# A change to a kernel

A Trainium2 kernel in raw Bass. Each change is traced through the code before it is run; then its result is given, and at the end why.

## The inputs

From the reference program:

~~~python
D_MODEL = 1024
BATCH = 1
SEQ = 1024
DEPTH = 2
HEAD_DIM = 64
ROPE_THETA = 500000.0
ROT_DIM = HEAD_DIM // 4
GRID_W = 64
EPS = 1e-6
NEG_INF = -1e30
QBLK = 128
A_HEADS = 3 * D_MODEL // (4 * HEAD_DIM)
A_WIDTH = A_HEADS * HEAD_DIM
A_PATTERNS = ((128, 1), (512, 4), (2048, 16))
B_GROUP_DIM = 64
B_GROUPS = D_MODEL // (4 * B_GROUP_DIM)
B_WIDTH = B_GROUPS * B_GROUP_DIM
B_CHUNK = 128
EVEN_IN = 3 * A_WIDTH + 2 * B_WIDTH
C_HEADS = D_MODEL // (2 * HEAD_DIM)
C_Q_RANK = D_MODEL // 4
C_KV_RANK = D_MODEL // 8
C_NOPE = HEAD_DIM
C_ROPE = HEAD_DIM // 2
C_V = HEAD_DIM
D_HEADS = D_MODEL // (2 * HEAD_DIM)
D_KV_HEADS = 2
D_GROUP = D_HEADS // D_KV_HEADS
D_THETA = 10000.0
ODD_IN = C_Q_RANK + C_KV_RANK + C_ROPE + (D_HEADS + 2 * D_KV_HEADS) * HEAD_DIM
N_EXPERTS = 16
EC_FACTOR = 2
EXPERT_FF = 512
DEPTH_2 = 1
CTX_LEN = 256
ATTN_WIDTH = D_MODEL // 2
N_Q_HEADS = ATTN_WIDTH // HEAD_DIM
N_KV_HEADS = N_Q_HEADS // 4
Q_PER_KV = N_Q_HEADS // N_KV_HEADS
WINDOW = 128
def setup_inputs(seed=0):
    out = dict(first_inputs(seed))
    for name, value in second_inputs(seed + 1).items():
        if name != "x":
            out[name + "_2"] = value
    return out
def setup_inputs(seed=0):
    import zlib
    import numpy as np
    out = dict(_drawn_inputs(seed))
    spreads = {}
    factors = {'norm_mix': 3.118,
     'even_gmlp_norm': 4.011,
     'even_b_spatial': 4.119,
     'odd_cq_norm': 8.0,
     'odd_ckv_norm': 8.0,
     'odd_dq_norm': 8.0,
     'odd_dk_norm': 8.0,
     'final_norm': 2.789,
     'ctx_2': 4.941,
     'norm1_g_2': 3.662,
     'sink_2': 8.0,
     'decay_w0_2': 3.373,
     'decay_w2_2': 3.79,
     'k_k_2': 64.0,
     'lnx_w_2': 64.0,
     'lnx_b_2': 200.0,
     'norm2_g_2': 8.0}
    for name, (base, spread) in spreads.items():
        noise = np.random.default_rng([zlib.crc32(name.encode()), seed]).standard_normal(out[name].shape)
        drawn = base * np.exp(spread * noise) if base else spread * noise
        out[name] = jnp.asarray(drawn.astype(out[name].dtype))
    for name, factor in factors.items():
        out[name] = (out[name] * factor).astype(out[name].dtype)
    return out
~~~

## The kernel

This version passes the check below. Parts that the changes do not touch are left out, as marked.

~~~python
from contextlib import contextmanager
import numpy as np
import concourse.bass as bass
from concourse import mybir
F32 = mybir.dt.float32
F32R = mybir.dt.float32r
U32 = mybir.dt.uint32
BF16 = mybir.dt.bfloat16
ALU = mybir.AluOpType
ACT = mybir.ActivationFunctionType
AX = mybir.AxisListType
P = 128
D = 1024
S = 1024
# ... lines 15 to 27 left out
T_ALL = CTX + S
# ... lines 29 to 36 left out
    def __init__(self, q, pieces, v, bias, out, col=0, width=1024, head=0, fresh=False, stacked=None):
        self.q, self.pieces, self.v, self.bias, self.out = q, pieces, v, bias, out
        self.col, self.width, self.head, self.fresh, self.stacked = col, width, head, fresh, stacked
# ... lines 40 to 47 left out
STAGES = [0]
@contextmanager
def stage(nc, *names):
    STAGES[0] += 1
    sems = [nc.alloc_semaphore(f"{n}_s{STAGES[0]}") for n in names]
    with nc.Block(no_gpsimd_drain=True) as block:
        yield (block, *sems)
    nc.clear_and_free_semaphores(sems)
    nc.all_engine_barrier()
class Chip:
    def __init__(self, nc, dram):
        self.nc, self.dram, self.n = nc, dram, 0
        self.psum = nc.alloc_psum_tensor("psum", [P, 8, BANK], F32)
    def at(self, name, kb, shape, dt=F32):
        self.n += 1
        nbytes = int(np.prod(shape[1:])) * (2 if dt == BF16 else 4)
        assert ARENA + kb * KB + nbytes <= 229344, (name, kb, shape)
        return self.nc.alloc_sbuf_tensor_at(f"{name}_{self.n}", shape, dt, offset=ARENA + int(kb * KB))
# ... lines 66 to 74 left out
def norm_rows(c, src, dst, tiles, gain, scr, source=None, result=None, columns=None):
# ... lines 76 to 123 left out
def transposes(c, groups, loads=()):
    nc, ps = c.nc, c.psum
# ... lines 126 to 167 left out
def rows_to_cols(c, rows, cols, tiles, chunks, col0=0, scale=None, shift=None, loads=()):
# ... lines 169 to 177 left out
def cols_in_parts(c, rows, cols, tiles, chunks, turned=None, scale=None, shift=None, loads=(), by_class=()):
    ps = c.psum
# ... lines 180 to 239 left out
    nc, ps = c.nc, c.psum
    on_act, act_evacuate, dve_evacuate = evacuate
    before = {u: sum(1 for v in range(u) if on_act(v) == on_act(u)) for u in range(len(units))}
# ... lines 243 to 279 left out
    def __init__(self, c, src, gain, kb, ring, tiles=TILES, source=None, first=None):
        self.src, self.gain, self.ring, self.source, self.first = src, gain, ring, source, first
# ... lines 282 to 285 left out
        self.rows = c.at("norm_rows", kb, [P, ring, D])
# ... lines 287 to 289 left out
    def __init__(self, c, src, kb, rows, cols, gain, columns=None, shift=None, kept=None, loads=()):
        self.src, self.rows, self.ring, self.cols = src, rows, rows.shape[1], cols
        self.gain, self.columns, self.shift, self.kept, self.loads = gain, columns, shift, kept, loads
# ... lines 293 to 302 left out
def project(c, cols, w_dram, spans, raw_kb, parts_kb, on_act, evacuate, kt=KT, tiles=TILES, rows=None, norm=None,
            scale=None, shift=None, turned=None, loads=(), store=None, tail=None, pool_first=None,
            dve_between=None, group_norms=(), stored_twice=False, dve_first=None, act_last=None):
    ps = c.psum
# ... lines 307 to 309 left out
    w_rows = w_dram.rearrange("(h k p) n -> h p k n", p=P, k=KP)
    pieces = len(spans) * hk
    kept_spans = len(spans) // 2 if stored_twice else len(spans)
    width = lambda n: spans[n // hk][1] - spans[n // hk][0]
# ... lines 314 to 321 left out
        bank = lambda g: 4 + g % 4 if g < 4 * hk else 6 + g % 2
    else:
        groups = kt * (tiles // quad)
        bank = lambda g: 4 + g % 4
# ... lines 326 to 353 left out
    with stage(c.nc, "weights_loaded_0", "weights_loaded_1", "high_ready", "low_ready", "unit_summed",
# ... lines 355 to 363 left out
        loaded = (l0, l1)
# ... lines 365 to 428 left out
        if pool_first is not None or (tail is not None and tail.parts):
            @block_.gpsimd
            def _(pool):
# ... lines 432 to 434 left out
                if tail is not None and tail.parts:
                    for t in range(tiles):
                        pool.wait_ge(tail_scaled, t + 1)
                        row = tail.rows[:, t % tail.ring]
# ... lines 439 to 622 left out
        def _(dve):
# ... lines 624 to 657 left out
            def scale_finished(t):
# ... lines 659 to 662 left out
                to, row, gains = tail.rows[:, t % tail.ring], tail.src[:, t], tail.gain_b[:]
                if tail.columns is not None:
                    to = to.rearrange("p (k q) -> p q k", k=tail.columns)
                    row, gains = (a.rearrange("p (q k) -> p q k", k=tail.columns) for a in (row, gains))
# ... lines 667 to 748 left out
def attention(c, works, scale, tiles_kb, extra_kb, width, sink=None, bias=None, loads=(), stores=(), dve_between=None):
    nc, ps = c.nc, c.psum
# ... lines 751 to 930 left out
def dilated_attention(c, qkT, vz, ag, bias, kb, stats_kb, loads, small, cond):
    nc, ps, dram = c.nc, c.psum, c.dram
# ... lines 933 to 964 left out
    rows = dram["h_scratch"]
    stats_at = lambda i: wide_st[:, i % 4, :, pair(i)]
    with stage(nc, "scores_ready", "scores_taken", "probs_ready", "ring_turned", "act_turned", "dve_turned", "weighted",
# ... lines 968 to 1016 left out
        def _(pe):
# ... lines 1018 to 1040 left out
            def turn(i):
                for u in (0, 1):
                    pe.wait_ge(probs_ready, 4 * i + 2 * u + 2)
                    bank = slot_free(place[i, u])
                    for a in (0, 1):
                        for ch in (0, 1):
                            col = (2 * a + ch) * P
# ... lines 1048 to 1199 left out
    nc, dram = c.nc, c.dram
# ... lines 1201 to 1243 left out
    ps = c.psum
# ... lines 1245 to 1272 left out
    def __init__(self, c, x, gain, kb, stats_kb, where=None):
# ... lines 1274 to 1285 left out
def out_and_residual(c, x, rows, rows_kb, w_dram, parts_kb, layer, router_kb, stats_kb, loads=()):
    dram = c.dram
# ... lines 1288 to 1299 left out
class Modulation:
# ... lines 1301 to 1304 left out
        self.rows = c.at("ada_rows", kb + 16 * self.SLOTS, [P, 2, BANK])
# ... lines 1306 to 1325 left out
        ps = self.c.psum
# ... lines 1327 to 1347 left out
    def on_scalar(self, act):
        for i in range(self.CHUNKS):
# ... lines 1350 to 1352 left out
            act.activation(self.rows[:, i % 2], self.c.psum[:, 4 + i % 2, :], ACT.Copy).then_inc(self.copied, 1)
# ... lines 1354 to 1364 left out
def experts(c, hT, wr, layer, ada_kb):
    nc, dram, ps = c.nc, c.dram, c.psum
# ... lines 1367 to 1382 left out
    RAW_SLOTS, PART_SLOTS = 6, 7
# ... lines 1384 to 1404 left out
    def load_piece(sp, n):
        slot = raw[:, n % RAW_SLOTS]
        if pieces[n][0] == "down":
            slot = slot.rearrange("p (k g) f -> p k (g f)", g=2)
        return sp.dma_start(slot, source(*pieces[n]))
    ada = Modulation(c, layer, ada_kb)
    with stage(nc, *ada.NAMES, "aff_cleared", "first_loaded", "pick_ready", "quarters_ready",
               "quarters_copied", "logits_ready", "max_off", "exp_ready", "aff_ready", "turned",
               "best_ready", "best_turned", "dve_step") as (
            block, *sems):
        ada.take(sems[:len(ada.NAMES)])
        (aff_cleared, first_loaded, pick_ready, quarters_ready, quarters_copied, logits_ready, max_off, exp_ready, aff_ready, turned,
         best_ready, best_turned, dve_step) = sems[len(ada.NAMES):]
# ... lines 1418 to 1431 left out
        def _(pe):
# ... lines 1433 to 1452 left out
            pe.transpose(ps[:, 3, 16:32], chosen[:, 1], c.ident[0:16, 0:16]).then_inc(best_turned, 1)
# ... lines 1454 to 1463 left out
        def _(dve):
# ... lines 1465 to 1472 left out
            dve.tensor_tensor(lg[:], flat, wide(sm[:, 0]), ALU.subtract).then_inc(max_off, 1)
# ... lines 1474 to 1496 left out
    with stage(nc, *[f"picked_{i}" for i in range(PICKS)], "picked_turned", "picked_high", "picked_low", "high_ready", "low_ready",
# ... lines 1498 to 1503 left out
        def _(sp):
            for n in range(RAW_SLOTS, len(pieces)):
                sp.wait_ge(low, n - RAW_SLOTS + 1)
                load_piece(sp, n).then_inc(loaded[n % RAW_SLOTS], 16)
# ... lines 1508 to 1579 left out
        def _(act):
# ... lines 1581 to 1604 left out
            for n in range(len(pieces) + AHEAD):
                if n == 2:
                    picked_hi(0)
                if n < len(pieces):
                    if n >= RAW_SLOTS:
                        act.wait_ge(loaded[n % RAW_SLOTS], 16 * (n // RAW_SLOTS))
                    if n >= PART_SLOTS:
                        act.wait_ge(used, n - PART_SLOTS + 1)
                    act.activation(part[:, n % PART_SLOTS, 0], raw[:, n % RAW_SLOTS], ACT.Copy).then_inc(high, 1)
                behind(n, gate_up_done, down_done)
        @block.vector
        def _(dve):
# ... lines 1617 to 1624 left out
            def picked_lo(e):
                for h in range(2):
                    dve.wait_ge(picked_high, 2 * e + h + 1)
                    lo, hi = (xT[:, i, 4 * h:4 * h + 4].rearrange("p a b -> p (a b)") for i in (1, 0))
                    dve.tensor_tensor(lo, ps[:, h, :], hi.bitcast(F32), ALU.subtract).then_inc(picked_low, 1)
            def down_done(e):
                if e + 1 < NE:
                    dve.wait_ge(act_high, e + 2)
                    lo, hi = (aT[:, i].rearrange("p a b -> p (a b)") for i in (1, 0))
                    dve.tensor_tensor(lo, ps[:, 4, :], hi.bitcast(F32), ALU.subtract).then_inc(act_low, 1)
            for n in range(len(pieces) + AHEAD):
                if n == 2:
                    picked_lo(0)
                if n < len(pieces):
                    dve.wait_ge(high, n + 1)
                    dve.tensor_tensor(part[:, n % PART_SLOTS, 1], raw[:, n % RAW_SLOTS],
                                      part[:, n % PART_SLOTS, 0].bitcast(F32), ALU.subtract).then_inc(low, 1)
                behind(n, gate_up_done, down_done)
def latent_heads(c, low, wq, wkv, qn, kn, qr, kr, vc):
    nc, ps = c.nc, c.psum
    lowT = c.at("latent_cols", 106, [P, 3, S])
    rows = c.at("c_q_rotated_rows", 157, [P, TILES, 256])
    tmp = [c.at("rope_tmp", 165 + 2 * i, [P, 4, 8, 16]) for i in range(4)]
    wide = rows[:].rearrange("p t (h e) -> p t h e", e=32)
    tok = lambda t: slice(t * P, (t + 1) * P)
# ... lines 1650 to 1659 left out
    at = {x: u for u, x in enumerate(units)}
    with stage(nc, "summed", "act_copied", "dve_copied", "high_ready", "rotated", "dve_step") as (
# ... lines 1662 to 1715 left out
        def _(act):
            for u, (kind, n, h) in enumerate(units):
                if kind in in_parts:
                    act.wait_ge(summed, u + 1)
                    src, high, _, _, _ = target(u)
                    act.activation(high, src, ACT.Copy).then_inc(high_ready, 1)
# ... lines 1722 to 1727 left out
        def _(dve):
            step = Step(dve, dve_step)
            for u, (kind, n, h) in enumerate(units):
                if kind in in_parts:
                    dve.wait_ge(high_ready, high_at(u))
                    _, _, src, high, to = target(u)
                    dve.tensor_tensor(to, src, high.bitcast(F32), ALU.subtract).then_inc(dve_copied, 1)
# ... lines 1735 to 1745 left out
    dram = c.dram
# ... lines 1747 to 1772 left out
        for at, h0, h1, tmp in ((3, 0, 8, q_tmp), (5, 8, 10, k_tmp)):
# ... lines 1774 to 1782 left out
        for kind, n in ((0, 256), (1, 128)):
# ... lines 1784 to 1841 left out
class Condition:
    def __init__(self, c):
        self.c = c
# ... lines 1845 to 1851 stand in the diff
    def on_sync(self, sp, cleared, loaded):
        dram = self.c.dram
        flat = lambda a: a.rearrange("(r p) -> r p", p=P)
        rows = [(0, flat(dram["b_ada_2"][0])), (48, flat(dram["c_2"][0])), (56, flat(dram["c_ctx_2"])),
                (64, dram["decay_w0_2"][0].rearrange("a (r p) -> (a r) p", p=P)),
                (72, dram["iclr_a0_2"][0].rearrange("a (r p) -> (a r) p", p=P)),
                (80, flat(dram["k_k_2"][0])), (84, flat(dram["k_a_2"][0])),
                (88, dram["r_k_2"][0].rearrange("(r a) e -> r (a e)", a=2)), (92, flat(dram["norm2_g_2"][0]))]
        sp.wait_ge(cleared, 2)
        for r, src in rows:
            sp.dma_start(self.va[r:r + src.shape[0], :], src).then_inc(loaded, 16)
        for tap in range(3):
# ... lines 1864 to 1869 stand in the diff
        pe.transpose(ps[:, 5, 0:P], self.va[:], self.c.ident[:])
        pe.transpose(ps[:, 6, 0:P], self.vb[:], self.c.ident[:]).then_inc(turned, 1)
    def on_vector(self, dve, turned, copied):
        c, ps = self.c, self.c.psum
# ... lines 1874 to 1880 left out
def second_block(c, x, xf, result):
    nc, dram, ps = c.nc, c.dram, c.psum
# ... lines 1883 to 1964 left out
    def sigmoid(a, b, t, act, p, step):
        col = (a - 2464) % D
# ... lines 1967 to 2006 left out
def mlp(c, x, h, up_raw, down_raw, w_up, w_down, up, down, hidden, act_tmp, gated, gate, result):
    nc, dram, ps = c.nc, c.dram, c.psum
# ... lines 2009 to 2012 left out
    with stage(nc, "up_loaded_0", "up_loaded_1", "down_loaded_0", "down_loaded_1", "up_high", "up_split",
# ... lines 2014 to 2074 left out
        def _(act):
            def up_hi(s):
# ... lines 2077 to 2080 left out
                act.activation(up[:, 0], up_raw[:, s % 2], ACT.Copy).then_inc(up_high, 1)
            def down_hi(s):
# ... lines 2083 to 2086 left out
                act.activation(down[:, 0], down_raw[:, s % 2], ACT.Copy).then_inc(down_high, 1)
            def square(s, half):
                for i in (2 * half, 2 * half + 1):
# ... lines 2090 to 2099 left out
                    act.activation(hidden[:, 0, i % 2, half * 512:(half + 1) * 512], act_tmp[:, 1, i % 2],
                                   ACT.Copy).then_inc(hidden_high, 1)
# ... lines 2102 to 2120 left out
        def _(dve):
# ... lines 2122 to 2149 left out
            def scale_finished(t):
# ... lines 2151 to 2153 left out
                dve.reciprocal(st[:, 2, t:t + 1], st[:, 1, t:t + 1]).then_inc(dve_step, 1)
                dve.wait_ge(dve_step, t + 1)
# ... lines 2156 to 2176 left out
                add(s, range(4, 8))
            scale_finished(TILES - 2)
            scale_finished(TILES - 1)
# ... lines 2180 to 2186 stand in the diff
    U0, U1 = 1, CTX + 2
    ub = c.at("conv_in", 110, [P, 2, T_ALL + 3])
    rw = c.at("rwkv_cols", 120.5, [P, 14, T_ALL])
    raw = c.at("weights_raw", 86, [P, 2, KT, P])
    raw_of = lambda p: first_raw[:, p] if p < 2 else raw[:, p % 2]
# ... lines 2192 to 2194 left out
    sc = c.at("bonus_rows", 207, [P, TILES, 8])
    ka = c.at("k_a_vectors", 207.25, [P, 2, 4])
    half = c.at("half_biases", 207.28125, [P, 16])
    rks = c.at("r_k_heads", 207.34375, [P, 4, 8])
    rate_bias = c.at("log_rate_bias", 5.4375, [P, 1])
    DEC = float(np.exp(-0.5))
    w_rows = w_in.rearrange("(k p) n -> p k n", p=P)
# ... lines 2202 to 2204 left out
    before = [sum(len(x) for x in units[:p]) for p in range(15)]
    pieces = [(0, 512), (512, 1024), (1024, T_ALL)]
    v_groups = [(0, 2, vctx, 0), (2, 6, vlat, 0), (6, 10, vlat, 4)]
    with stage(nc, "weights_loaded_0", "weights_loaded_1", "high_ready", "low_ready", "edges_cleared", "summed",
# ... lines 2209 to 2212 left out
        loaded = (l0, l1)
        @block.sync
        def _(sp):
            for p, j in enumerate(order):
# ... lines 2217 to 2224 stand in the diff
        def _(pool):
            for col in (0, CTX + 1, T_ALL + 2):
                pool.memset(ub[:, :, col:col + 1], 0.0).then_inc(edges, 1)
# ... lines 2228 to 2265 left out
                    turn_values(p - 1 - V_AT)
        @block.scalar
        def _(act):
# ... lines 2269 to 2275 stand in the diff
            for p, j in enumerate(order):
                if p + 1 < 14:
                    split(p + 1)
# ... lines 2279 to 2283 left out
                if 0 <= p - 2 - K_AT < 4:
                    i = p - 2 - K_AT
                    act.wait_ge(key_maxed, 3 * i + 3)
                    act.activation(rw[:, i], rw[:, i], ACT.Sqrt).then_inc(key_rooted, 1)
# ... lines 2288 to 2294 left out
                if 0 <= p - 1 - V_AT < 4:
                    i = p - 1 - V_AT
                    for q, (t0, t1, to, first) in enumerate(v_groups):
                        act.wait_ge(v_turned, 3 * i + q + 1)
                        act.activation(to[:, first:first + t1 - t0, i * P:(i + 1) * P],
                                       ps[:, 6 + (3 * i + q) % 2, 0:(t1 - t0) * P].rearrange("p (t n) -> p t n", n=P),
                                       ACT.Copy).then_inc(v_copied, 1)
            act.wait_ge(convolved, 13)
            act.activation(rw[0:32, 12, :], rw[0:32, 12, :], ACT.Tanh).then_inc(tanh_done, 1)
            act.wait_ge(tanh_done, 1)
        @block.vector
        def _(dve):
            step = Step(dve, dve_step)
            def split(p):
                n = widths[order[p]]
                dve.wait_ge(high, p + 1)
                dve.tensor_tensor(part[:, p % 2, 1, :, 0:n], raw_of(p)[:, :, 0:n],
                                  part[:, p % 2, 0, :, 0:n].bitcast(F32), ALU.subtract).then_inc(low, 1)
# ... lines 2313 to 2321 left out
            for p, j in enumerate(order):
# ... lines 2323 to 2341 left out
                tap = lambda i: conv[0:n, 14 * i + j:14 * i + j + 1]
                for o, n_tok, d in (((U0, CTX, 0),) * with_ctx(j)) + ((U1, S, CTX),):
                    u, out = ub[0:n, p % 2], rw[0:n, j, d:d + n_tok]
                    step(dve.tensor_scalar(out, u[:, o - 1:o - 1 + n_tok], tap(0), None, ALU.mult))
                    step(dve.scalar_tensor_tensor(out, u[:, o:o + n_tok], tap(1), out, ALU.mult, ALU.add))
                    step(dve.scalar_tensor_tensor(out, u[:, o + 1:o + 1 + n_tok], tap(2), out, ALU.mult, ALU.add))
                dve.nop().then_inc(convolved, 1)
# ... lines 2349 to 2355 stand in the diff
        k.order = c.at("order_masks", 51 + 0.5 * d, [P, 2, 64])
# ... lines 2357 to 2363 stand in the diff
        cm = dram["const_scan_masks"][d]
        loads += [(k.order[:], cm[:, 0:128].rearrange("p (a t) -> p a t", a=2)),
                  (k.neighbour_turned[:], cm[:, 192:256]),
# ... lines 2367 to 2369 left out
    for n in range(4):
# ... lines 2371 to 2374 left out
        b.bt, b.kt, b.bb, b.kb, b.rk = b.rate, b.e3, b.lw, b.F, b.kd
        H = 74 + 12.5 * n if n < 3 else 38
        b.LL = c.at("pairs", H, [P, 2, 2, 2, 2, 64])
        b.M = c.at("inverse", H + 4, [P, 4, 64])
        b.MT = c.at("inverse_turned", H + 5, [P, 4, 64])
# ... lines 2380 to 2387 stand in the diff
        b.ge = c.at("decay_to_end", 55.25 + n / 32, [P, 4])
        streams.append(b)
    tiles = [list(range(NT)), [1, 0] + list(range(NT - 1, 1, -1))]
    v_rows = lambda C, t, cols: vctx[C, t, cols] if t < 2 else vlat[C, t - 2, cols]
# ... lines 2392 to 2456 left out
def scan(c, loads, tiles_of, streams, masks, rw, v_rows, y, sc, ka, half, rate_bias, rks, keep, eye, w2, DEC):
    nc, ps = c.nc, c.psum
    kk, r_, k_ = rw[:, 8:12, :], rw[:, 0:4, :], rw[:, 4:8, :]
    tok = lambda t: slice(t * P, (t + 1) * P)
    half_of = lambda par: slice(64 * par, 64 * par + 64)
# ... lines 2462 to 2466 left out
    slot = lambda par, jj: 2 * par + jj
    CH = [(cc, half_of(cc)) for cc in (0, 1)]
    def first_blocks(a, level, d):
        v = a.rearrange("p (g two n) -> p g two n", two=2, n=2 << level) if len(a.shape) == 2 else \
            a.rearrange("p h (g two n) -> p h g two n", two=2, n=2 << level)
        return v[:, :, d, :] if len(a.shape) == 2 else v[:, :, :, d, :]
    first_half = lambda d: slice(32 * d, 32 * d + 32)
# ... lines 2474 to 2489 stand in the diff
                sp.dma_start(to, source).then_inc(tables_loaded, 16)
            sp.wait_ge(tables_loaded, 16 * (len(loads) - 4))
        @block.tensor
        def _(pe):
            pe.wait_ge(lora_loaded, 64)
            def stream(d, g, b, s, A):
                B = A + 1
                order = (0, 1) if d == 0 else (1, 0)
                for i, t in enumerate(tiles_of[d]):
                    emit = t >= 2
                    if i >= 1:
# ... lines 2501 to 2510 stand in the diff
                    pe.wait_ge(s["r_scaled"], i + 1)
                    pe.wait_ge(s["scaled"], i + 1)
                    for kind, key in ((0, b.bt), (1, b.kt)):
                        for jj in (0, 1):
                            for cc, C in CH:
                                for par in (0, 1):
                                    o = (2 * kind + jj) * P
                                    last = pe.matmul(ps[C, A + par, o:o + P].rearrange("p (a n) -> p a n", a=2),
                                                     key[half_of(par), jj, C], b.ar[half_of(par), jj, :, C],
                                                     start=True, stop=True)
# ... lines 2521 to 2546 stand in the diff
                        for par, jj in HEADS:
                            h4 = slot(par, jj)
                            for cc, C in CH:
                                last = pe.matmul(ps[C, A, h4 * 32:(h4 + 1) * 32], b.LL[C, par, 0, jj, 0, :],
                                                 first_blocks(b.M[C, h4], level, d), start=True, stop=True)
                        last.then_inc(s["x_done"], 1)
                        yield
# ... lines 2554 to 2560 stand in the diff
                            for cc, C in CH:
                                out = ps[C, B, h4 * 32:(h4 + 1) * 32]
                                if level < 4:
                                    last = pe.matmul(out, b.MT[C, h4], b.X[C, h4], start=True, stop=True)
# ... lines 2565 to 2567 left out
                        last.then_inc(s["m_done"], 1)
                        yield
                    pe.wait_ge(s["mt_ready"], 6 * i + 6)
                    if i == 0:
                        pe.wait_ge(s["state_cleared"], 1)
                    for q, cc in enumerate(order):
                        C, n = half_of(cc), 2 * i + q
# ... lines 2575 to 2580 left out
                        last.then_inc(s["a_state_done"], 1)
                        yield
                        pe.wait_ge(s["z_ready"], n + 1)
                        for h4 in range(4):
                            last = pe.matmul(ps[C, A + cc, 256 + h4 * 64:256 + (h4 + 1) * 64], b.MT[C, h4], b.Z[C, h4],
                                             start=True, stop=True)
                        last.then_inc(s["u_done"], 1)
                        yield
# ... lines 2589 to 2603 stand in the diff
                                for par in (0, 1):
                                    last = pe.matmul(ps[C, A + par, 128 + jj * 64:128 + (jj + 1) * 64],
                                                     b.ar[half_of(par), jj, 1, C],
# ... lines 2607 to 2610 left out
                    if emit:
                        pe.wait_ge(s["y_started"], sum(1 for x in tiles_of[d][:i + 1] if x >= 2))
# ... lines 2613 to 2626 left out
        def _(act):
            def stream(d, g, b, s, A):
                B = A + 1
                for i, t in enumerate(tiles_of[d]):
# ... lines 2631 to 2642 left out
                    act.activation(b.e3[:], b.F[:], ACT.Exp, scale=-1.0)
                    act.activation(b.ge[:], halves(b.F)[:, :, 63 if d == 0 else 0], ACT.Exp)
                    act.activation(b.e1[:], b.F[:], ACT.Exp).then_inc(s["exps_ready"], 1)
# ... lines 2646 to 2657 stand in the diff
                        C = half_of(cc)
                        yield
                        act.wait_ge(s["u_done"], 2 * i + q + 1)
# ... lines 2661 to 2668 left out
        def _(pool):
            def stream(d, g, b, s, A):
                pool.memset(b.S[:, 0], 0.0).then_inc(s["state_cleared"], 1)
                pool.wait_ge(s["state_cleared"], 1)
                pool.memset(b.XW[:, :, second_half(d)], 0.0).then_inc(s["x_wide_cleared"], 1)
                for i, t in enumerate(tiles_of[d]):
# ... lines 2675 to 2692 left out
                    pool.tensor_tensor(b.rk[:], r_[:, 2 * g:2 * g + 2, tok(t)], b.kd[:], ALU.mult)\
                        .then_inc(s["ends_scaled"], 1)
# ... lines 2695 to 2701 left out
                    pool.tensor_tensor(b.MT[:], b.MT[:], eye[:].unsqueeze(1).to_broadcast([P, 4, 64]), ALU.add)\
                        .then_inc(s["mt_ready"], 1)
# ... lines 2704 to 2715 left out
                    yield
                    yield
            take_turns([stream(*x) for x in every], LAG)
# ... lines 2719 to 2724 stand in the diff
                pair = slice(2 * g, 2 * g + 2)
                wide = lambda a: a.unsqueeze(1).to_broadcast([P, 4, a.shape[-1]])
                mask = masks[d]
                for i, t in enumerate(tiles_of[d]):
                    emit = t >= 2
# ... lines 2730 to 2756 left out
                    dve.wait_ge(s["mt_ready"], 6 * i + 1)
                    dve.transpose(flat(b.M), flat(b.MT)).then_inc(s["m_ready"], 1)
                    yield
                    for level in range(5):
                        n = 5 * i + level
                        dve.wait_ge(s["x_done"], n + 1)
# ... lines 2763 to 2773 stand in the diff
                            dve.wait_ge(s["mt_ready"], 6 * i + 5)
                            target = b.MT[:, :, second_half(d)]
                            dve.tensor_tensor(target, target, ps[:, B, 0:128].rearrange("p (h n) -> p h n", h=4),
                                              ALU.add).then_inc(s["mt_ready"], 1)
                        else:
                            dve.wait_ge(s["m_ready"], n + 1)
                            target = first_blocks(b.M[:], level, d)
                            dve.tensor_tensor(target, target, ps[:, B, 0:128]
                                              .rearrange("p (h g n) -> p h g n", h=4, n=2 << level), ALU.add)\
                               .then_inc(s["m_ready"], 1)
                            dve.wait_ge(s["m_ready"], n + 2)
                            dve.transpose(flat(b.MT), flat(b.M)).then_inc(s["mt_ready"], 1)
                        yield
                    for q, cc in enumerate((0, 1) if d == 0 else (1, 0)):
                        C, n = half_of(cc), 2 * i + q
                        dve.wait_ge(s["a_state_done"], n + 1)
                        dve.tensor_tensor(b.Z[C].rearrange("p (a h) n -> p a (h n)", a=2), ps[C, A:A + 2, 0:128],
                                          b.LKV[C].rearrange("p (a h) n -> p a (h n)", a=2), ALU.add)\
                           .then_inc(s["z_ready"], 1)
# ... lines 2793 to 2799 left out
                        yield
                    yield
                    if emit:
# ... lines 2803 to 2810 stand in the diff
                            dve.tensor_tensor(out, out, tile_y, ALU.add).then_inc(s["tile_done"], 1)
                        dve.wait_ge(s["tile_done"], i + 1)
                    else:
# ... lines 2814 to 2823 left out
def even_bias():
    step = np.arange(384)[None, :] - P - np.arange(P)[:, None]
    held = (abs(step) <= 64).astype(np.int64) + (step % 4 == 0)
    wide = np.where(held > 0, np.log(np.maximum(held, 1)) * HD ** 0.5, NEG)
    col = np.arange(256)
# ... lines 2829 to 2833 left out
    before, after = np.where(k >= q, 0, NEG), np.where(k <= q, 0, NEG)
# ... lines 2835 to 2838 left out
def scan_masks():
# ... lines 2840 to 2847 left out
    col = np.arange(32)
    for level in range(5):
# ... lines 2850 to 2864 left out
def build(nc, dram, out):
    c = Chip(nc, dram)
    result_stored = nc.alloc_semaphore("result_stored")
    c.ident = c.at("identity", 0, [P, P])
# ... lines 2869 to 2873 left out
    with stage(nc, "eps_set", "identity_loaded") as (block, eps_set, identity_loaded):
# ... lines 2875 to 2880 left out
        def _(sp):
            sp.dma_start(c.ident[:], dram["const_identity"]).then_inc(identity_loaded, 16)
# ... lines 2883 to 2893 left out
    arrays, dram = {}, {}
# ... lines 2895 to 2897 left out
        dram[name] = nc.dram_tensor("in_" + name, a.shape, F32, kind="ExternalInput").ap()
    for name in ("h_scratch", "x_scratch", "g_scratch", "mod_scratch"):
        dram[name] = nc.dram_tensor(name, (S, D), F32).ap()
# ... lines 2901 to 2903 left out
~~~

## The check

Each version is built for the chip and then run in the instruction-level simulator with its race detector on. The run must end, and the outputs must be finite and agree with the reference within bounds. A version can fail by a data race, a semaphore race, a deadlock, NaN or inf, wrong values, a read of memory that it has not written, or a refusal by the build. The simulator fills memory that was never written with NaN and refuses most reads of bytes that still belong to an earlier tile. The race detector takes semaphore waits and drains, with what follows from them, as order. Queue order serves between TensorE's matmuls and transposes, except in the row-tile case below; on another engine it does not order a compute instruction's write after an earlier compute instruction's read, whatever the distance. It also counts as data races, when nothing orders them, two engines on one PSUM bank and 32-partition quadrant, reads included; two matmuls from different row tiles of one tiling mode into one bank and quadrant; and two Pool instructions in which different Q7 cores both read or both write the same 16 partitions, the cores being counted from each operand's start partition. A wait on an engine's compute instruction covers its earlier compute instructions. Most reads of SBUF or PSUM bytes last written under another tensor's name are refused, padding included.

## Change 1, to the kernel above

~~~diff
--- before.py
+++ after.py
@@ -1845,7 +1845,7 @@
         self.va, self.vb = c.at("vector_rows", 206, [P, P]), c.at("conv_rows", 206.5, [P, P])
         c.vT, c.conv = c.at("vector_cols", 4.75, [P, 100]), c.at("conv_cols", 5.25, [P, 42])
         c.mod = c.at("modulation", 5.5, [P, 96])
-    LOADS = 18
+    LOADS = 24
     def on_pool(self, pool, cleared):
         pool.memset(self.va[:], 0.0).then_inc(cleared, 1)
         pool.memset(self.vb[:], 0.0).then_inc(cleared, 1)
@@ -1864,6 +1864,9 @@
             cw = dram["conv_w_2"][0, tap]
             sp.dma_start(self.vb[14 * tap:14 * tap + 12, :], flat(cw[0:1536])).then_inc(loaded, 16)
             sp.dma_start(self.vb[14 * tap + 12:14 * tap + 13, 0:64], cw[1536:1600].unsqueeze(0)).then_inc(loaded, 16)
+            for row in (64, 96):
+                sp.dma_start(self.vb[14 * tap + 12:14 * tap + 13, row:row + 32], cw[1568:1600].unsqueeze(0))\
+                  .then_inc(loaded, 16)
             sp.dma_start(self.vb[14 * tap + 13:14 * tap + 14, 0:96], cw[1600:1696].unsqueeze(0)).then_inc(loaded, 16)
     def on_tensor(self, pe, turned):
         ps = self.c.psum
@@ -2180,7 +2183,7 @@
 def rwkv(c, h, hc, w_in, conv, vT, first_raw):
     nc, dram, ps = c.nc, c.dram, c.psum
     NT = T_ALL // P
-    widths = [P] * 12 + [64, 96]
+    widths = [P] * 13 + [96]
     starts = [768 + P * j for j in range(12)] + [768 + 1536, 768 + 1600]
     K_AT, V_AT, R_AT = 0, 4, 8
     order = [4, 5, 6, 7, 8, 9, 10, 11, 0, 1, 2, 3, 12, 13]
@@ -2217,8 +2220,13 @@
                 if p >= 4:
                     sp.wait_ge(low, p - 1)
                 if p >= 2:
-                    sp.dma_start(raw_of(p)[:, :, 0:widths[j]], w_rows[:, :, starts[j]:starts[j] + widths[j]])\
+                    own = 64 if j == 12 else widths[j]
+                    sp.dma_start(raw_of(p)[:, :, 0:own], w_rows[:, :, starts[j]:starts[j] + own])\
                       .then_inc(loaded[p % 2], 16)
+                if j == 12:
+                    for row in (64, 96):
+                        sp.dma_start(raw_of(p)[:, :, row:row + 32], w_rows[:, :, starts[j] + 32:starts[j] + 64])\
+                          .then_inc(loaded[p % 2], 16)
                 if p == 3:
                     sp.dma_start(blocks[:], dram["const_head_blocks"]).then_inc(blocks_loaded, 16)
         @block.gpsimd
@@ -2269,7 +2277,7 @@
             def split(p):
                 n = widths[order[p]]
                 if p >= 2:
-                    act.wait_ge(loaded[p % 2], 16 * (p // 2))
+                    act.wait_ge(loaded[p % 2], 16 * (p // 2 + (2 if order[p] == 12 else 0)))
                     act.wait_ge(summed, before[p - 1])
                 act.activation(part[:, p % 2, 0, :, 0:n], raw_of(p)[:, :, 0:n], ACT.Copy).then_inc(high, 1)
             split(0)
@@ -2349,7 +2357,7 @@
     y = c.at("y_rows", 58, [P, TILES, 512])
     keep = c.at("chunk_starts", 54, [P, 256])
     eye = c.at("chunk_identity", 55, [P, 64])
-    w2 = c.at("lora_weights", 111.5, [64, 2, 512])
+    w2 = c.at("lora_weights", 111.5, [P, 2, 512])
     masks = []
     for d in range(2):
         k = Tables()
@@ -2357,7 +2365,7 @@
         k.neighbour_turned = c.at("neighbour_mask_turned", 52 + 0.25 * d, [P, 64])
         k.levels = c.at("level_masks", 52.5 + 0.625 * d, [P, 5, 32])
         masks.append(k)
-    loads = [(w2[32 * i:32 * i + 32, d], dram[name][0, d]) for d in (0, 1)
+    loads = [(w2[64 * i:64 * i + 32, d], dram[name][0, d]) for d in (0, 1)
              for i, name in ((0, "decay_w2_2"), (1, "iclr_a2_2"))]
     loads += [(keep[:], dram["const_chunk_starts"][:, 0:256]), (eye[:], dram["const_chunk_identity"])]
     for d, k in enumerate(masks):
@@ -2380,8 +2388,8 @@
         b.X = c.at("below_diagonal", H + 6, [P, 4, 32])
         b.XW = c.at("below_diagonal_wide", WIDE + n, [P, 4, 64])
         b.tm = c.at("b_and_k_rows", H + 6.5, [P, 2, 256])
-        LZ = c.at("L_k_v_and_a_state", H + 8.5, [P, 8, 64])
-        b.LKV, b.Z, b.LB = LZ[:, 0:4], LZ[:, 4:8], LZ[:].rearrange("p h n -> p (h n)")
+        b.LKV = c.at("L_k_v", H + 8.5, [P, 4, 64])
+        b.Z = c.at("a_state", H + 9.5, [P, 4, 64])
         b.U = b.LKV
         b.S = c.at("state", H + 10.5, [P, 3, 2, 64])
         b.SG = c.at("state_decayed", H + 12, [P, 2, 64])
@@ -2474,16 +2482,17 @@
     second_half = lambda d: slice(32 - 32 * d, 64 - 32 * d)
     names = ("lora_done", "tanh_done", "log_ready", "running_ready", "exps_ready", "key_scaled", "key_ready", "scaled",
              "ends_scaled", "r_scaled", "near_ready", "pairs_done", "pairs_masked", "bk_turned", "bk_copied", "lkv_done", "lkv_copied",
-             "bonus_added", "mt_ready", "m_ready", "x_done", "x_masked", "x_wide_cleared", "m_done", "a_state_done", "z_ready",
+             "mt_ready", "m_ready", "x_done", "x_masked", "x_wide_cleared", "m_done", "a_state_done", "z_ready",
              "u_done", "u_ready", "decayed", "s_done", "state_ready", "y_started", "y_done", "tile_done", "state_cleared")
     both = [f"{n}_{i}" for i in range(4) for n in names]
-    with stage(nc, "dve_step", "lora_loaded", "tables_loaded", *both) as (
-            block, dve_step, lora_loaded, tables_loaded, *sems):
+    with stage(nc, "dve_step", "lora_cleared", "lora_loaded", "tables_loaded", *both) as (
+            block, dve_step, lora_cleared, lora_loaded, tables_loaded, *sems):
         sem = [dict(zip(names, sems[i * len(names):(i + 1) * len(names)])) for i in range(4)]
         every = [(i // 2, i % 2, streams[i], sem[i], 2 * i) for i in range(4)]
         LAG = PHASES // 4
         @block.sync
         def _(sp):
+            sp.wait_ge(lora_cleared, 2)
             for to, source in loads[:4]:
                 sp.dma_start(to, source).then_inc(lora_loaded, 16)
             for to, source in loads[4:]:
@@ -2501,10 +2510,11 @@
                         pe.wait_ge(s["tile_done"], i)
                     for jj in (0, 1):
                         j = 2 * g + jj
-                        for kind in (0, 1):
-                            rows = slice(32 * kind, 32 * kind + 32)
-                            last = pe.matmul(ps[:, A + kind, jj * P:(jj + 1) * P], w2[rows, d, j * P:(j + 1) * P],
-                                             rw[rows, 12, tok(t)], start=True, stop=True)
+                        for cc, C in CH:
+                            for kind in (0, 1):
+                                rows, ch = half_of(kind), j * P + 64 * cc
+                                last = pe.matmul(ps[C, A + kind, jj * P:(jj + 1) * P], w2[rows, d, ch:ch + 64],
+                                                 rw[rows, 12, tok(t)], start=True, stop=True)
                     last.then_inc(s["lora_done"], 1)
                     for _ in range(4):
                         yield
@@ -2521,26 +2531,27 @@
                     last.then_inc(s["pairs_done"], 1)
                     yield
                     yield
+                    pe.wait_ge(s["ends_scaled"], i + 1)
                     pe.wait_ge(s["pairs_masked"], i + 1)
+                    for n, src in enumerate((b.bb, b.kb)):
+                        for jj in (0, 1):
+                            col = 256 + n * P + jj * 64
+                            for cc, C in CH:
+                                for par in (0, 1):
+                                    R = half_of(par)
+                                    last = pe.matmul(ps[C, A + par, col:col + 64], src[R, jj, C], c.ident[R, R],
+                                                     start=True, stop=True)
+                    last.then_inc(s["bk_turned"], 1)
                     for par, jj in HEADS:
                         h = 4 * g + 2 * jj + par
                         for cc, C in CH:
-                            last = pe.matmul(ps[C, B, slot(par, jj) * 64:(slot(par, jj) + 1) * 64],
+                            last = pe.matmul(ps[C, A + cc, slot(par, jj) * 64:(slot(par, jj) + 1) * 64],
                                              b.LL[C, par, 1, jj, 0, :], v_rows(C, t, slice(h * 64, h * 64 + 64)),
                                              start=True, stop=True)
-                    pe.wait_ge(s["ends_scaled"], i + 1)
-                    if emit:
-                        for jj in (0, 1):
-                            last = pe.matmul(ps[:, B, 256:260], b.rk[:, jj], rks[:, 2 * g + jj, 4 * g:4 * g + 4],
-                                             start=(jj == 0), stop=(jj == 1))
                     last.then_inc(s["lkv_done"], 1)
-                    for n, src in enumerate((b.bb, b.kb)):
-                        for jj in (0, 1):
-                            col = n * 256 + jj * P
-                            last = pe.transpose(ps[:, A, col:col + P], src[:, jj], c.ident[:])
-                    last.then_inc(s["bk_turned"], 1)
                     yield
                     pe.wait_ge(s["bk_copied"], i + 1)
+                    pe.wait_ge(s["lkv_copied"], 2 * i + 1)
                     for level in range(5):
                         n = 5 * i + level
                         pe.wait_ge(s["m_ready"], n + 1)
@@ -2554,7 +2565,7 @@
                         if n == 4:
                             pe.wait_ge(s["x_wide_cleared"], 1)
                         if level == 0:
-                            pe.wait_ge(s["lkv_copied"], i + 1)
+                            pe.wait_ge(s["lkv_copied"], 2 * i + 2)
                         pe.wait_ge(s["x_masked"], n + 1)
                         pe.wait_ge(s["mt_ready"], n + i + 1)
                         for h4 in range(4):
@@ -2589,15 +2600,21 @@
                         pe.wait_ge(s["u_ready"], n + 1)
                         for jj in (0, 1):
                             for par in (0, 1):
-                                col, h = (2 * jj + par) * 64, 4 * g + 2 * jj + par
+                                col, h = jj * 64, 4 * g + 2 * jj + par
                                 out = ps[half_of(par), A + cc, 256 + jj * 64:256 + (jj + 1) * 64]
-                                pe.matmul(out, b.tm[C, 0, col:col + 64], b.U[C, slot(par, jj)], start=True, stop=False)
-                                last = pe.matmul(out, b.tm[C, 1, col:col + 64], v_rows(C, t, slice(h * 64, h * 64 + 64)),
+                                pe.matmul(out, b.tm[C, par, col:col + 64], b.U[C, slot(par, jj)], start=True, stop=False)
+                                last = pe.matmul(out, b.tm[C, par, P + col:P + col + 64], v_rows(C, t, slice(h * 64, h * 64 + 64)),
                                                  start=False, stop=True)
                         last.then_inc(s["s_done"], 1)
                         yield
                     if emit:
                         pe.wait_ge(s["state_ready"], 2 * i + 2)
+                        for jj in (0, 1):
+                            for cc, C in CH:
+                                for par in (0, 1):
+                                    h = 4 * g + 2 * jj + par
+                                    pe.matmul(ps[C, A + par, 384 + jj:385 + jj], b.rk[half_of(par), jj, C],
+                                              rks[half_of(par), 2 * g + jj, h:h + 1], start=True, stop=True)
                         for q, cc in enumerate(order):
                             C = half_of(cc)
                             for jj in (0, 1):
@@ -2646,12 +2663,12 @@
                     for _ in range(4):
                         yield
                     act.wait_ge(s["bk_turned"], i + 1)
-                    act.activation(b.tm[:].rearrange("p a b -> p (a b)"), ps[:, A, :], ACT.Copy)\
-                       .then_inc(s["bk_copied"], 1)
                     act.wait_ge(s["lkv_done"], i + 1)
-                    width = 260 if t >= 2 else 256
-                    act.activation(b.LB[:, 0:width], ps[:, B, 0:width], ACT.Copy, scale=-1.0)\
-                       .then_inc(s["lkv_copied"], 1)
+                    act.activation(b.LKV[half_of(0)].rearrange("p h n -> p (h n)"), ps[half_of(0), A, 0:256], ACT.Copy,
+                                   scale=-1.0).then_inc(s["lkv_copied"], 1)
+                    act.activation(b.tm[:], ps[:, A:A + 2, 256:512], ACT.Copy).then_inc(s["bk_copied"], 1)
+                    act.activation(b.LKV[half_of(1)].rearrange("p h n -> p (h n)"), ps[half_of(1), B, 0:256], ACT.Copy,
+                                   scale=-1.0).then_inc(s["lkv_copied"], 1)
                     for _ in range(11):
                         yield
                     for q, cc in enumerate((0, 1) if d == 0 else (1, 0)):
@@ -2719,6 +2736,8 @@
         @block.vector
         def _(dve):
             step = Step(dve, dve_step)
+            for row in (32, 96):
+                dve.memset(w2[row:row + 32], 0.0).then_inc(lora_cleared, 1)
             dve.wait_ge(tables_loaded, 16 * (len(loads) - 4))
             def stream(d, g, b, s, A):
                 B = A + 1
@@ -2763,11 +2782,6 @@
                         below = b.X[:] if level < 4 else b.XW[:, :, first_half(d)]
                         dve.tensor_tensor(below, ps[:, A, 0:128].rearrange("p (h n) -> p h n", h=4),
                                           wide(mask.levels[:, level]), ALU.mult).then_inc(s["x_masked"], 1)
-                        if emit and level == 3:
-                            bonus = sc[:, t - 2, 4 * g:4 * g + 4]
-                            dve.wait_ge(s["lkv_copied"], i + 1)
-                            dve.tensor_tensor(bonus, bonus, b.LB[:, 256:260], ALU.subtract)\
-                               .then_inc(s["bonus_added"], 1)
                         yield
                         dve.wait_ge(s["m_done"], n + 1)
                         if level == 4:
@@ -2803,8 +2817,9 @@
                         row = t - 2
                         out = y[:, row, 256 * g:256 * g + 256].rearrange("p (j a e) -> p a j e", a=2, e=64)
                         tile_y = ps[:, A:A + 2, 128:256].rearrange("p a (j e) -> p a j e", e=64)
+                        bonus = sc[:, row, 4 * g:4 * g + 4].rearrange("p (j a) -> p a j", a=2)
                         dve.wait_ge(s["y_done"], sum(1 for x in tiles_of[d][:i + 1] if x >= 2))
-                        dve.wait_ge(s["bonus_added"], sum(1 for x in tiles_of[d][:i + 1] if x >= 2))
+                        step(dve.tensor_tensor(bonus, bonus, ps[:, A:A + 2, 384:386], ALU.add))
                         if i < tiles_of[1 - d].index(t):
                             dve.tensor_copy(out, tile_y).then_inc(s["tile_done"], 1)
                         else:
~~~

### Trace

1. The hunks in diff order.
 - `LOADS` 18 to 24, with two extra DMAs per tap into `vb` row 14*tap+12, columns 64:96 and 96:128.
 - `widths[12]` 64 to 128, with two extra weight DMAs on `loaded[0]` at j = 12 and a higher wait in ACT's `split`.
 - `w2` from 64 to 128 partitions. The iclr rows move to 64:96, and rows 32:64 and 96:128 are cleared by DVE (`lora_cleared`).
 - `LZ` is split into `LKV` and `Z`; `LB` and `bonus_added` go.
 - Lora, b/k turning, L_k·v and bonus matmuls become 64-row, 64-column tiles. `lkv_copied` counts two per tile, and the layout of `tm` changes.
 - ACT copies are reordered. The bonus add moves to the end of the tile and reads PSUM columns 384:386.

2. Does `LOADS` match? `rows` has nine entries. Each tap now issues 2 + 2 + 1 = 5 DMAs, so 9 + 15 = 24. Row 12 of a tap holds cw[1536:1600] in 0:64, then cw[1568:1600] twice. The highest such row is 40, inside 128. `sp.wait_ge(cleared, 2)` puts the clears first, and the destinations are disjoint. The transposed columns 12, 26 and 40 therefore have taps on all 128 partitions.

3. Weight loading at p = 12 (`order[12]` is 12). `loaded[0]` gets one DMA each at p = 2, 4, 6, 8, 10, giving 80, then three more, giving 128. ACT waits 16*(6+2) = 128, the full total, so no partial count can satisfy it. SP first waits `low` 11, so split 10 has finished with `raw[:, 0]` and ACT's wait for 80 has passed. At p = 13, `loaded[1]` has six DMAs and the wait is 96. The three column ranges 0:64, 64:96, 96:128 fill the slot that `raw_of(p)[:, :, 0:128]` reads.

4. Convolution for j = 12. `n` becomes 128, and `ub[0:n, p % 2]` and `rw[0:n, 12, ...]` follow it. The pad columns are cleared on all partitions by `pool.memset(ub[:, :, col:col + 1], 0.0)`. The PSUM-to-`ub` lines are left out; twelve of the other groups already use 128. Results: rw[0:32] is decay (then Tanh), 32:64 iclr, 64:96 iclr, 96:128 iclr, all finite.

5. Does anything read an unwritten part of `w2`? DMAs fill 0:32 and 64:96 for both d; the memsets fill 32:64 and 96:128 under the same name. SP waits `lora_cleared` 2 before the lora DMAs, and PE waits `lora_loaded` 64, so the memsets precede PE's read. DVE runs the memsets before its `tables_loaded` wait, so no cycle arises. `w2` spans 111.5 to 115.5 KB, while stream 2 ends at 99 + 12.5 = 111.5 and `rw` starts at 120.5. The overlap with `conv_in` (from 110) is with a tensor of the earlier stage.

6. Lora values and banks. Kind 0 uses rows 0:64, where rows 32:64 meet zeros; kind 1 uses 64:128 likewise. The output `ps[C, A + kind, ...]` takes weights `ch = j * P + 64 * cc`, so partition p still holds channel j*128+p. Row tile 0 writes bank A only, and row tile 1 writes A+1 only, so no pair of row tiles shares a bank.

7. Turning b and k. `src[R, jj, C]` against `c.ident[R, R]` gives [token, channel], in bank A+par, columns 256+128n+64jj, at most 512. K starts at 64*par, so row tile par owns bank A+par. The `pairs_masked` wait frees the banks from DVE, and `ends_scaled` covers `bb` and `kb`. Could waiting on `ends_scaled` earlier form a cycle? It formerly stood before the increment of `lkv_done`, so nothing that Pool needs from that step was published sooner.

8. L_k·v goes to `ps[C, A + cc, 0:256]` with K = C, so row tile cc owns bank A+cc. This is the same ownership as step 7, in columns 0:256. Every group is start and stop in one matmul, so cleared written-bits hurt no open sum.

9. ACT reads half 0 of A, then both banks 256:512, then half 1 of B. Can PE collide with the last read? After `bk_copied` i+1 and `lkv_copied` 2i+1, PE writes only bank A (`ps[C, A, h4 * 32...]`). Its first write into B waits `lkv_copied` 2i+2. For i = 0 these are 1 and 2; for i = 9, 19 and 20. The x matmul of row tile 1 in bank A, quadrants 2 and 3, follows turning writes of row tile 0 there; `bk_copied` orders them. Bank B is ordered the same way.

10. Layout of `tm`: `tm[:, par, 128n + 64jj]`. The state update reads `b.tm[C, par, col:col + 64]` for b and `P + col` for k, with col = 64jj. That matches, and row tile cc still writes bank A+cc. `LKV` has slot 2*par+jj and the sign -1 as before. DVE's Z add reads `LKV` after `a_state_done`, behind PE's wait for 2i+2. `Z` lies at H+9.5 to H+10.5, where `S` begins, and is written by DVE before PE reads it.

11. Bonus matmuls: `b.rk[half_of(par), jj, C]` (K = 64, M = 64) against one column of `rks`. Head h = 4g+2jj+par belongs to half par of pair 2g+jj, so the former two-pair sum reduces to this term, assuming the left-out `rks` fill is zero off its own head as the old sum required. The output is bank A+par, columns 384 and 385. The `u` result held those columns; `u_ready` and `state_ready` 2i+2 close its reader and the state reader. The y matmuls that follow have row tile par in the same bank. The bonus groups are closed before the y groups start, so their clears damage no partial y.

12. Does the later y part, from other row tiles, collide with the bonus? PE waits `y_started` before it. The lines of its increment are left out, but a wait on a PE compute instruction after the bonus covers the bonus too.

13. `rk` is now read late. Is it overwritten first? `b.rk` is `b.kd`. PE issues the lora of tile i+1 only after `tile_done` for tile i, which follows `y_done`, which follows the bonus. Whether the first write of `kd` in the next tile depends on that lora is in left-out lines. The iclr factor belongs to the key, which makes the dependence likely, though it is not printed.

14. DVE bonus add: `sc` viewed as "p a j" against `ps[:, A:A + 2, 384:386]`, also (par, jj). The sign is right: formerly it subtracted a negated value. Only one input is PSUM. `y_done` precedes it, and `step(...)` waits for its completion, so the other direction's stream reads a settled `sc`. `tile_done` comes later and keeps PE out of the banks.

15. Removed waits: DVE's `lkv_copied` i+1 served only the bonus, and `bonus_added` has neither increment nor wait left. The two ACT increments of `lkv_copied` come from one engine in order.

16. No printed line gives a fault. The riskiest new access is the late PE read of `b.rk`, closed by the `tile_done` wait before the next lora, with its last link unprinted. Next is ACT's last read of bank B, closed by `lkv_copied` 2i+2. The forecast is a pass.

Verdict before the run: it passes the check (chance of passing: 80 in 100).

### Result

The version passed the check. It also gave the right result on a Trainium2 chip.

## Why change 1 passed

A near version failed with a data race:

~~~text
PsumBankConflict: PSUM bank conflict (core 0): PE WRITE(psum) and the earlier DVE READ(psum) both use PSUM bank 1, partitions 0-31, and nothing orders them: the earlier instruction is DVE instruction #2760 and engine PE is only synchronized with DVE instructions through #2759.
Prior Instruction I-39388 : DVE TensorTensor wait:S[decayed_0_s26]>=6 out=[dt.float32@state_235_28425_set:[[384, 128], [1, 128]]] in=[dt.float32@psum_set+768:[[4096, 128], [1, 128]], dt.float32@state_decayed_236_28426_set:[[128, 128], [1, 128]]] op=AluOpType.add  update:S[state_ready_0_s26]++1
[cut]
~~~

From that version to this one:

~~~diff
--- before.py
+++ after.py
@@ -2609,4 +2609,5 @@
                         yield
                     if emit:
+                        pe.wait_ge(s["state_ready"], 2 * i + 2)
                         for jj in (0, 1):
                             for cc, C in CH:
@@ -2615,5 +2616,4 @@
                                     pe.matmul(ps[C, A + par, 384 + jj:385 + jj], b.rk[half_of(par), jj, C],
                                               rks[half_of(par), 2 * g + jj, h:h + 1], start=True, stop=True)
-                        pe.wait_ge(s["state_ready"], 2 * i + 2)
                         for q, cc in enumerate(order):
                             C = half_of(cc)
~~~

The bonus matmuls are the new PE writes that could most easily break. They write `ps[C, A + par, 384 + jj:385 + jj]` in banks A and A+1, straight after the state matmuls. DVE reads the state result there from columns 256:384 of bank A+cc. `pe.wait_ge(s["state_ready"], 2 * i + 2)` stands before them and covers both chunks' state adds.

In the near version that wait stood after the bonus. Its message names a DVE add that reads `psum_set+768`, which is bank 1 from column 256, waits `decayed_0` for 6 and raises `state_ready_0`. This is the second chunk of i = 2, the first tile with t >= 2 in direction 0. PE was synchronized only through the instruction before it. The message does not print the PE instruction; likely it is a bonus matmul with par = 1 and C = 0:64. The columns are disjoint, but the rule goes by bank and 32-partition quadrant, as the message and the Trainium skill's PSUM page both state, and the page counts it as a hardware error.

Row tiles stay apart too. Bonus and first y matmuls of row tile par use bank A+par, and state matmuls of row tile cc use bank A+cc. DVE's bonus read follows `y_done`, and `tile_done` precedes the next lora writes.

The trace in hindsight. The forecast was right. Step 11 decided it, with "`u_ready` and `state_ready` 2i+2 close its reader and the state reader", although step 16 ranked the late read of `b.rk` as riskier. Step 1 is false in one item: the L_k·v matmuls do not become 64-row, 64-column tiles, since before the change they already read `b.LL[C, ...]` and wrote `ps[C, B, ...]`, and only their bank and their place in the order change. Nothing later rests on that item. Step 4 rested on left-out PSUM-to-`ub` lines, step 11 on the left-out `rks` fill, step 12 on the left-out `y_started` increment, and step 13 called the `kd` dependence "likely". The passing run with the race detector settles the orders of steps 12 and 13 for that detector, and the right values settle the `rks` fill. The chip's right result is a separate run and agrees.

To carry over. When a new matmul is placed in unused columns of a PSUM bank, check that PE has already waited for every other engine's last read of that bank and quadrant, since disjoint columns do not separate them.
